# FFN down-projection: seven-product blocks turned into a generator and interleaved with the up-projection under a manual PE order, with the two-tile remainder moved to the end

A Trainium2 kernel in Tile, reviewed for correctness before it was run.

## The reference

~~~python
import jax, jax.numpy as jnp
from jax import lax
import numpy as np
D_MODEL = 1024
BATCH = 1
SEQ = 512
DEPTH = 2
N_HEADS = 8
D_NOPE = 64
D_ROPE = 32
D_QK = D_NOPE + D_ROPE
D_V = 64
Q_LORA = 256
KV_LORA = 128
ATTN_WIDTH = N_HEADS * D_V
ROPE_THETA = 10000.0
Q_BLOCK = 128
CONV_WIDTH = 512
CONV_K = 3
D_FF = 2816
FFN_CONV_K = 3
PLE_DIM = 256
EPS = 1e-6
SPLITS = (
    Q_LORA,
    Q_LORA + KV_LORA,
    Q_LORA + KV_LORA + D_ROPE,
    Q_LORA + KV_LORA + D_ROPE + CONV_WIDTH,
    Q_LORA + KV_LORA + D_ROPE + 2 * CONV_WIDTH,
    Q_LORA + KV_LORA + D_ROPE + 3 * CONV_WIDTH,
)
IN_COLS = SPLITS[-1] + 2 * D_MODEL
kernel_name = "hybrid_mla_shortconv_convffn_ple_encoder"
def rmsnorm(x, g):
    xf = x.astype(jnp.float32)
    y = xf * lax.rsqrt(jnp.mean(xf * xf, axis=-1, keepdims=True) + EPS)
    return (y * g.astype(jnp.float32)).astype(x.dtype)
def dwconv(u, w):
    c = u.shape[-1]
    k = w.shape[0]
    pad = (k - 1) // 2
    return lax.conv_general_dilated(
        u, w[:, None, :].astype(u.dtype), window_strides=(1,), padding=[(pad, pad)],
        dimension_numbers=("NWC", "WIO", "NWC"), feature_group_count=c)
def rope_tables(positions):
    inv = ROPE_THETA ** (-jnp.arange(0, D_ROPE, 2, dtype=jnp.float32) / D_ROPE)
    ang = positions.astype(jnp.float32)[..., None] * inv
    return jnp.cos(ang)[:, :, None, :], jnp.sin(ang)[:, :, None, :]
def apply_rope(t, cos, sin):
    tf = t.astype(jnp.float32)
    t1, t2 = jnp.split(tf, 2, axis=-1)
    out = jnp.concatenate([t1 * cos - t2 * sin, t2 * cos + t1 * sin], axis=-1)
    return out.astype(t.dtype)
def split_norm(t, g):
    return jnp.concatenate([rmsnorm(t[..., :D_NOPE], g[:D_NOPE]),
                            rmsnorm(t[..., D_NOPE:], g[D_NOPE:])], axis=-1)
def block_attention(q, k, v):
    b, s, h, _ = q.shape
    nq = s // Q_BLOCK
    qb = q.reshape(b, nq, Q_BLOCK, h, D_QK).transpose(1, 0, 2, 3, 4)
    scale = D_QK ** -0.5
    def one_block(qi):
        sc = jnp.einsum("bqhd,bkhd->bhqk", qi, k).astype(jnp.float32) * scale
        pr = jax.nn.softmax(sc, axis=-1).astype(v.dtype)
        return jnp.einsum("bhqk,bkhd->bqhd", pr, v)
    o = lax.map(one_block, qb)
    return o.transpose(1, 0, 2, 3, 4).reshape(b, s, h * D_V)
def setup_inputs(seed: int = 0) -> dict:
    key = jax.random.key(seed)
    ks = jax.random.split(key, 24)
    f32 = jnp.float32
    def nrm(k, shape, fan_in, scale=1.0):
        return jax.random.normal(k, shape, f32) * (scale * fan_in ** -0.5)
    def gain(k, shape):
        return 1.0 + 0.02 * jax.random.normal(k, shape, f32)
    offsets = jax.random.randint(ks[2], (BATCH, 1), 0, 4096, dtype=jnp.int32)
    positions = (offsets + jnp.arange(SEQ, dtype=jnp.int32)[None, :]).astype(jnp.int32)
    return {
        "x": jax.random.normal(ks[0], (BATCH, SEQ, D_MODEL), f32),
        "p": jax.random.normal(ks[1], (DEPTH, BATCH, SEQ, PLE_DIM), f32),
        "positions": positions,
        "w_in": nrm(ks[3], (DEPTH, D_MODEL, IN_COLS), D_MODEL),
        "b_gate": 0.01 * jax.random.normal(ks[4], (DEPTH, 2 * D_MODEL), f32),
        "g_mix": gain(ks[5], (DEPTH, D_MODEL)),
        "g_q_lat": gain(ks[6], (DEPTH, Q_LORA)),
        "w_uq": nrm(ks[7], (DEPTH, Q_LORA, N_HEADS * D_QK), Q_LORA),
        "g_kv_lat": gain(ks[8], (DEPTH, KV_LORA)),
        "w_ukv": nrm(ks[9], (DEPTH, KV_LORA, N_HEADS * (D_NOPE + D_V)), KV_LORA),
        "g_q_head": gain(ks[10], (DEPTH, D_QK)),
        "g_k_head": gain(ks[11], (DEPTH, D_QK)),
        "w_attn_up": nrm(ks[12], (DEPTH, ATTN_WIDTH, D_MODEL), ATTN_WIDTH),
        "w_conv": nrm(ks[13], (DEPTH, CONV_K, CONV_WIDTH), CONV_K),
        "w_conv_up": nrm(ks[14], (DEPTH, CONV_WIDTH, D_MODEL), CONV_WIDTH),
        "w_o": nrm(ks[15], (DEPTH, D_MODEL, D_MODEL), D_MODEL, 0.5),
        "g_ffn": gain(ks[16], (DEPTH, D_MODEL)),
        "w_up": nrm(ks[17], (DEPTH, D_MODEL, 2 * D_FF), D_MODEL),
        "w_ffn_conv": nrm(ks[18], (DEPTH, FFN_CONV_K, 2 * D_FF), FFN_CONV_K),
        "w_down": nrm(ks[19], (DEPTH, D_FF, D_MODEL), D_FF, 0.5),
        "g_ple": gain(ks[20], (DEPTH, D_MODEL)),
        "w_ple_gate": nrm(ks[21], (DEPTH, D_MODEL, D_MODEL), D_MODEL),
        "w_ple": nrm(ks[22], (DEPTH, PLE_DIM, D_MODEL), PLE_DIM, 0.5),
    }
def reference(x, p, positions, w_in, b_gate, g_mix, g_q_lat, w_uq, g_kv_lat, w_ukv,
              g_q_head, g_k_head, w_attn_up, w_conv, w_conv_up, w_o, g_ffn, w_up,
              w_ffn_conv, w_down, g_ple, w_ple_gate, w_ple):
    b, s, _ = x.shape
    cos, sin = rope_tables(positions)
    for i in range(DEPTH):
        h = rmsnorm(x, g_mix[i])
        z = h @ w_in[i]
        c_q, c_kv, k_r, cb, cc, cx, gates = jnp.split(z, SPLITS, axis=-1)
        q = (rmsnorm(c_q, g_q_lat[i]) @ w_uq[i]).reshape(b, s, N_HEADS, D_QK)
        kv = (rmsnorm(c_kv, g_kv_lat[i]) @ w_ukv[i]).reshape(b, s, N_HEADS, D_NOPE + D_V)
        k_nope, v = kv[..., :D_NOPE], kv[..., D_NOPE:]
        k_rope = jnp.broadcast_to(k_r[:, :, None, :], (b, s, N_HEADS, D_ROPE))
        k = jnp.concatenate([k_nope, k_rope], axis=-1)
        q = split_norm(q, g_q_head[i])
        k = split_norm(k, g_k_head[i])
        q = jnp.concatenate([q[..., :D_NOPE], apply_rope(q[..., D_NOPE:], cos, sin)], axis=-1)
        k = jnp.concatenate([k[..., :D_NOPE], apply_rope(k[..., D_NOPE:], cos, sin)], axis=-1)
        y_attn = block_attention(q, k, v)
        y_conv = cb * dwconv(cc * cx, w_conv[i])
        g = jax.nn.sigmoid((gates + b_gate[i]).astype(jnp.float32)).astype(x.dtype)
        g_a, g_c = g[..., :D_MODEL], g[..., D_MODEL:]
        merged = g_a * (y_attn @ w_attn_up[i]) + g_c * (y_conv @ w_conv_up[i])
        x = x + merged @ w_o[i]
        h = rmsnorm(x, g_ffn[i])
        u = dwconv(h @ w_up[i], w_ffn_conv[i])
        a, val = u[..., :D_FF], u[..., D_FF:]
        x = x + (jax.nn.silu(a) * val) @ w_down[i]
        h = rmsnorm(x, g_ple[i])
        pg = jax.nn.sigmoid((h @ w_ple_gate[i]).astype(jnp.float32)).astype(x.dtype)
        x = x + pg * (p[i] @ w_ple[i])
    return x
_drawn_inputs = setup_inputs
def setup_inputs(seed=0):
    import zlib
    import numpy as np
    out = dict(_drawn_inputs(seed))
    spreads = {}
    factors = {'b_gate': 8.0,
     'g_mix': 4.045,
     'g_q_lat': 8.0,
     'g_kv_lat': 8.0,
     'g_q_head': 8.0,
     'g_k_head': 8.0,
     'g_ffn': 5.259,
     'g_ple': 8.0}
    for name, (base, spread) in spreads.items():
        noise = np.random.default_rng([zlib.crc32(name.encode()), seed]).standard_normal(out[name].shape)
        drawn = base * np.exp(spread * noise) if base else spread * noise
        out[name] = __import__('jax').numpy.asarray(drawn.astype(out[name].dtype))
    for name, factor in factors.items():
        out[name] = (out[name] * factor).astype(out[name].dtype)
    return out
~~~

## The kernel before

This version passed the check below.

~~~python
import math
from contextlib import ExitStack
import numpy as np
import concourse.bass as bass
import concourse.tile as tile
from concourse import mybir
from concourse.masks import make_identity
from concourse._compat import with_exitstack
F32 = mybir.dt.float32
F32R = mybir.dt.float32r
BF16 = mybir.dt.bfloat16
I32 = mybir.dt.int32
AF = mybir.ActivationFunctionType
ALU = mybir.AluOpType
AX = mybir.AxisListType
P = 128
L = 2
S = 512
NT = S // P
D = 1024
KD = D // P
H = 8
DN = 64
DR = 32
DQK = DN + DR
DV = 64
QL = 256
KVL = 128
A1 = QL + KVL + DR
CW = 512
NC = CW // P
FF = 2816
NJ = FF // P
EPS = 1e-6
CHUNKS = ((0, 2), (2, 6), (6, 10), (10, 14), (14, 18), (18, 22))
HS = S // 2
MAGIC = 12582912.0
LAG1 = 2
LAG2 = 3
FILL = 50
def _turn_parts(e):
    from fractions import Fraction
    pi = Fraction(31415926535897932384626433832795028841971, 10**40)
    c = Fraction(2) ** e / (2 * pi)
    c -= math.floor(c)
    c1 = Fraction(round(c * 2**12), 2**12)
    c2 = Fraction(round((c - c1) * 2**24), 2**24)
    c3 = c - c1 - c2
    return float(c1), float(c2), float(np.float32(float(c3)))
@with_exitstack
def encoder_kernel(ctx, tc, x_in, pT, pos, inv, w_a1, w_z, w_g, w_uq, w_ukv, w_au, w_cu, w_o,
                   w_up, w_down, w_pg, w_ple, b_gate, g_norm, g_lat, g_nope, g_rope, w_conv,
                   w_fconv, out):
    nc = tc.nc
    cp = ctx.enter_context(tc.tile_pool(name="cp", bufs=1))
    wp = ctx.enter_context(tc.tile_pool(name="wp", bufs=5))
    tmp = ctx.enter_context(tc.tile_pool(name="tmp", bufs=2))
    sm = ctx.enter_context(tc.tile_pool(name="sm", bufs=4))
    ps = ctx.enter_context(tc.tile_pool(name="ps", bufs=2, space=bass.MemoryType.PSUM))
    xs = cp.tile([P, NT, D], F32, name="xs")
    hh = cp.tile([P, NT, KD, P], F32R, name="hh")
    hl = cp.tile([P, NT, KD, P], F32R, name="hl")
    ident = cp.tile([P, P], F32, name="ident")
    negh = cp.tile([P, 24], F32, name="negh")
    def psum(tag="mm"):
        return ps.tile([P, S], F32, tag=tag, name="ps_" + tag, bufs={"mm": 2, "av": 1, "sc": 2, "tp": 3}[tag])
    def weight(src, n=1024):
        raw = wp.tile([P, n], F32, tag="raw", name="raw", bufs=3)
        nc.sync.dma_start(raw, src)
        h = wp.tile([P, n], F32R, tag="wh", name="wh")
        lo = wp.tile([P, n], F32R, tag="wl", name="wl")
        nc.scalar.copy(h, raw)
        nc.vector.tensor_sub(lo, raw, h.bitcast(F32))
        return h, lo
    def mm3(o, st, mv, start, stop, more=False):
        nc.tensor.matmul(o, st[0], mv[0], start=start, stop=False, skip_group_check=more)
        nc.tensor.matmul(o, st[0], mv[1], start=False, stop=False, skip_group_check=more)
        nc.tensor.matmul(o, st[1], mv[0], start=False, stop=stop, skip_group_check=more)
    def split(hi, lo, src):
        nc.scalar.copy(hi, src)
        nc.vector.tensor_sub(lo, src, hi.bitcast(F32))
    def rsqrt_eps(ms, n):
        r = sm.tile([P, n], F32, tag=f"rs{n}", name=f"rs{n}")
        nc.gpsimd.tensor_scalar_add(ms, ms, EPS)
        nc.gpsimd.tensor_tensor(r, ms, negh[:, :n], ALU.pow)
        return r
    def load_x(t):
        nc.sync.dma_start(xs[:, t, :], x_in[t * P:(t + 1) * P, :])
    load_x(0)
    make_identity(nc, ident)
    nc.gpsimd.memset(negh, -0.5)
    def load_gain(l, i, pool):
        g = pool.tile([P, D], F32, tag="gbc", name="gbc", bufs=1)
        nc.sync.dma_start(g, g_norm[l, i:i + 1, :].broadcast_to([P, D]))
        return g
    def norm(t, g, pool):
        junk = pool.tile([P, D], BF16, tag="junk", name="junk", bufs=1)
        ms = sm.tile([P, 1], F32, tag="ms", name="ms")
        nc.scalar.activation(junk, xs[:, t, :], AF.Square, scale=1.0 / 32.0, accum_out=ms)
        r = rsqrt_eps(ms, 1)
        for half in range(2):
            c = slice(half * 512, half * 512 + 512)
            ht = pool.tile([P, 512], F32, tag="ht", name="ht", bufs=3)
            nc.vector.scalar_tensor_tensor(ht, xs[:, t, c], r, g[:, c], ALU.mult, ALU.mult)
            tp = psum("tp")
            for j in range(4):
                nc.tensor.transpose(tp[:, j * P:(j + 1) * P], ht[:, j * P:(j + 1) * P], ident)
            dst = (slice(None), t, slice(half * 4, half * 4 + 4), slice(None))
            split(hh[dst], hl[dst], tp.rearrange("p (j q) -> p j q", j=4))
    cosT = cp.tile([P, NT, 16], F32, name="cosT")
    sinT = cp.tile([P, NT, 16], F32, name="sinT")
    def rope_tables():
        V = nc.vector
        n = NT * 16
        with tc.tile_pool(name="rp", bufs=1) as rp:
            def T(nm):
                return rp.tile([P, n], F32, name=nm)
            def rint(o, a, scale=None):
                if scale is None:
                    V.tensor_scalar_add(o, a, MAGIC)
                else:
                    V.tensor_scalar(o, a, scale, MAGIC, ALU.mult, ALU.add)
                V.tensor_scalar_add(o, o, -MAGIC)
            posi = rp.tile([P, NT], I32, name="posi")
            nc.sync.dma_start(posi, pos)
            posf = rp.tile([P, NT], F32, name="posf")
            V.tensor_copy(posf, posi)
            invb = rp.tile([P, 16], F32, name="invb")
            nc.sync.dma_start(invb, inv.broadcast_to([P, 16]))
            ang, a0, a1, a2, r0 = T("ang"), T("a0"), T("a1"), T("a2"), T("r0")
            for t in range(NT):
                V.tensor_scalar_mul(ang[:, t * 16:(t + 1) * 16], invb, posf[:, t:t + 1])
            rint(a0, ang, 2.0 ** -20)
            V.scalar_tensor_tensor(r0, a0, -(2.0 ** 20), ang, ALU.mult, ALU.add)
            rint(a1, r0, 2.0 ** -9)
            V.scalar_tensor_tensor(r0, a1, -512.0, r0, ALU.mult, ALU.add)
            rint(a2, r0)
            V.tensor_sub(r0, r0, a2)
            s1, s2, s3, u, w = T("s1"), T("s2"), T("s3"), T("u"), T("w")
            V.tensor_scalar_mul(s3, r0, float(np.float32(1.0 / (2.0 * math.pi))))
            V.memset(s1, 0.0)
            V.memset(s2, 0.0)
            for a, e in ((a0, 20), (a1, 9), (a2, 0)):
                c1, c2, c3 = _turn_parts(e)
                V.tensor_scalar_mul(u, a, c1)
                rint(w, u)
                V.tensor_sub(u, u, w)
                V.tensor_add(s1, s1, u)
                V.scalar_tensor_tensor(s2, a, c2, s2, ALU.mult, ALU.add)
                V.scalar_tensor_tensor(s3, a, c3, s3, ALU.mult, ALU.add)
            rint(w, s1)
            V.tensor_sub(s1, s1, w)
            V.tensor_add(s2, s2, s3)
            for off, dst in ((0.0, sinT), (0.25, cosT)):
                V.scalar_tensor_tensor(u, s1, off, s2, ALU.add, ALU.add)
                rint(w, u)
                V.tensor_sub(u, u, w)
                nc.scalar.activation(dst.rearrange("p t d -> p (t d)"), u, AF.Sin,
                                     scale=float(np.float32(2.0 * math.pi * (1.0 - 2.0 ** -22))))
    def pool(name, l):
        cm = tc.tile_pool(name=f"{name}{l}", bufs=1, reuse_waits="tile")
        p = cm.__enter__()
        return p, lambda: cm.__exit__(None, None, None)
    def layer(l, first):
        wa = []
        if first:
            nrm, close_nrm = pool("nrm", l)
            g1 = load_gain(l, 0, nrm)
            for i in range(4):
                wa.append(weight(w_a1[l, i], 2 * A1))
                if i < 3:
                    load_x(i + 1)
                norm(i, g1, nrm)
            close_nrm()
        else:
            wa = [weight(w_a1[l, i], 2 * A1) for i in range(4)]
        mid, close_mid = pool("mid", l)
        mix, close_mix = pool("mix", l)
        lat_p, close_lat = pool("lat", l)
        glat = mix.tile([P, QL + KVL], F32, name="glat")
        nc.sync.dma_start(glat, g_lat[l:l + 1, :].broadcast_to([P, QL + KVL]))
        wu = []
        for i in range(2):
            raw = wp.tile([P, H * DQK], F32, tag="raw", name="raw", bufs=3)
            nc.sync.dma_start(raw, w_uq[l, i])
            w = tuple(lat_p.tile([P, H * DQK], F32R, name=f"wu{i}{n}") for n in "hl")
            split(w[0], w[1], raw)
            wu.append(w)
        wkv = weight(w_ukv[l])
        grope = mix.tile([P, 2, DR], F32, name="grope")
        nc.sync.dma_start(grope, g_rope[l:l + 1].broadcast_to([P, 2, DR]))
        gcol = mix.tile([P, 2], F32, name="gcol")
        nc.gpsimd.memset(gcol, 1.0)
        nc.sync.dma_start(gcol[:DN, :], g_nope[l])
        wcv = mix.tile([P, NC, 3], F32, name="wcv")
        nc.sync.dma_start(wcv, w_conv[l])
        bg = mid.tile([P, 16], F32, name="bg")
        nc.sync.dma_start(bg, b_gate[l])
        qcol = mix.tile([P, 1], F32, name="qcol")
        cg = mix.tile([P, 2, NT, DR], F32, name="cg")
        sg = mix.tile([P, 2, NT, DR], F32, name="sg")
        ycv = mid.tile([P, NC, S], F32, name="ycv")
        yat = mid.tile([P, NC, S], F32, name="yat")
        qc = mix.tile([P, NT, H, DQK], F32, name="qc")
        kc = mix.tile([P, NT, H, DQK], F32, name="kc")
        vv = mix.tile([P, NT, H, 2 * DV], F32R, name="vv")
        lq_h, lq_l, lkv = (lat_p.tile([P, NT, 2, P], F32R, name=n) for n in ("lq_h", "lq_l", "lkv"))
        krope = lat_p.tile([P, NT, DR], F32, name="krope")
        def tables():
            nc.vector.tensor_scalar(qcol, gcol[:, 0:1], gcol[:, 1:2], DQK ** -0.5, ALU.mult, ALU.mult)
            if first:
                rope_tables()
            for i in range(2):
                for tab, o in ((cosT, cg), (sinT, sg)):
                    for hf in range(2):
                        c = slice(hf * 16, hf * 16 + 16)
                        nc.gpsimd.tensor_tensor(o[:, i, :, c], tab,
                                                grope[:, i:i + 1, c].to_broadcast([P, NT, 16]), ALU.mult)
        def rope(o, src, i, t, nh, eng):
            c = cg[:, i, t:t + 1, :].to_broadcast([P, nh, DR])
            s = sg[:, i, t:t + 1, :].to_broadcast([P, nh, DR])
            A = sm.tile([P, nh, DR], F32, tag=f"ra{nh}", name="ra", bufs=1)
            B = sm.tile([P, nh, DR], F32, tag=f"rb{nh}", name="rb", bufs=1)
            eng.tensor_tensor(A, src, c, ALU.mult)
            eng.tensor_tensor(B, src, s, ALU.mult)
            nc.gpsimd.tensor_tensor(o[:, :, 0:16], A[:, :, 0:16], B[:, :, 16:32], ALU.subtract)
            nc.gpsimd.tensor_tensor(o[:, :, 16:32], A[:, :, 16:32], B[:, :, 0:16], ALU.add)
        def t2(nm):
            return tmp.tile([P, S], F32, tag="t2", name=nm, bufs=4)
        def ws(o, w, rhs, nk, width, off, cols=slice(0, S), ks=None):
            for k in range(nk) if ks is None else ks:
                c = slice(k * width + off, k * width + off + P)
                mm3(o, (w[0][:, c], w[1][:, c]), (rhs[0](k, cols), rhs[1](k, cols)), k == 0, k == nk - 1)
        def hsel(b):
            return lambda k, c: b[:, c.start // P:c.stop // P, k, :]
        hT = (hsel(hh), hsel(hl))
        hS = (lambda k, c: hh[:, c.start // P, k, :], lambda k, c: hl[:, c.start // P, k, :])
        lat_ = {}
        def latents(t):
            pa = psum("av" if t == 2 else "mm")
            for k in range(KD):
                wh, wl = wa[k // 2]
                c = slice((k % 2) * A1, (k % 2) * A1 + A1)
                mm3(pa[:, :A1], (hh[:, t, k, :], hl[:, t, k, :]), (wh[:, c], wl[:, c]), k == 0, k == KD - 1)
            junk = sm.tile([P, A1], BF16, tag="junkl", name="junkl", bufs=1)
            ms = sm.tile([P, 3], F32, tag="ms3", name="ms3")
            o = 0
            for i, n in enumerate((QL, KVL, DR)):
                nc.scalar.activation(junk[:, o:o + n], pa[:, o:o + n], AF.Square, scale=n ** -0.5,
                                     accum_out=ms[:, i:i + 1])
                o += n
            r = rsqrt_eps(ms, 3)
            lat = lat_p.tile([P, QL + KVL], F32, tag="lat", name="lat", bufs=2)
            nc.vector.scalar_tensor_tensor(lat[:, :QL], pa[:, :QL], r[:, 0:1], glat[:, :QL], ALU.mult, ALU.mult)
            nc.vector.scalar_tensor_tensor(lat[:, QL:], pa[:, QL:QL + KVL], r[:, 1:2], glat[:, QL:], ALU.mult, ALU.mult)
            nc.vector.tensor_scalar_mul(krope[:, t, :], pa[:, QL + KVL:A1], r[:, 2:3])
            lat_[t] = lat
        def latents_t(t):
            lat = lat_[t]
            tp = psum("tp")
            for j in range(3):
                nc.tensor.transpose(tp[:, j * P:(j + 1) * P], lat[:, j * P:(j + 1) * P], ident)
            split(lq_h[:, t], lq_l[:, t], tp[:, :2 * P].rearrange("p (j q) -> p j q", j=2))
            split(lkv[:, t, 0, :], lkv[:, t, 1, :], tp[:, 2 * P:3 * P])
        def heads(t):
            kr = sm.tile([P, 1, DR], F32, tag="kr", name="kr", bufs=2)
            rope(kr, krope[:, t:t + 1, :], 1, t, 1, nc.gpsimd)
            nc.scalar.copy(kc[:, t, :, DN:], kr.to_broadcast([P, H, DR]))
            pq = [psum("sc"), psum("sc")]
            for n in range(2):
                c = slice(n * 384, n * 384 + 384)
                for k in range(2):
                    mm3(pq[n][:, :384], (lq_h[:, t, k, :], lq_l[:, t, k, :]), (wu[k][0][:, c], wu[k][1][:, c]),
                        k == 0, k == 1)
            lk = (lkv[:, t, 0, :], lkv[:, t, 1, :])
            pk = psum("av")
            mm3(pk, lk, (wkv[0][:, :512], wkv[1][:, :512]), True, True)
            q6, q2 = qc[:, t, 0:6, :DN], qc[:, t, 6:8, :DN]
            kn = kc[:, t, :, :DN]
            qr = lat_p.tile([P, H, DR], F32, tag="qr", name="qr", bufs=2)
            nc.scalar.copy(q6, pq[0][:, :384].rearrange("p (h d) -> p h d", h=6))
            nc.scalar.copy(q2, pq[1][:, :P].rearrange("p (h d) -> p h d", h=2))
            nc.scalar.copy(qr, pq[1][:, P:384].rearrange("p (h d) -> p h d", h=H))
            nc.scalar.copy(kn, pk.rearrange("p (h d) -> p h d", h=H))
            pv = psum("tp")
            mm3(pv, lk, (wkv[0][:, 512:], wkv[1][:, 512:]), True, True)
            split(vv[:, t, :, :DV], vv[:, t, :, DV:], pv.rearrange("p (h d) -> p h d", h=H))
            sq = lat_p.tile([P, 1280], F32, tag="sq", name="sq", bufs=1)
            nc.scalar.activation(sq[:, :512].rearrange("p (h d) -> p h d", h=H), qc[:, t, :, :DN], AF.Square, scale=DN ** -0.5)
            nc.scalar.activation(sq[:, 512:1024].rearrange("p (h d) -> p h d", h=H), kn, AF.Square, scale=DN ** -0.5)
            nc.scalar.activation(sq[:, 1024:], qr.rearrange("p h d -> p (h d)"), AF.Square, scale=DR ** -0.5)
            ms = sm.tile([P, 24], F32, tag="ms24", name="ms24", bufs=2)
            nc.vector.tensor_reduce(ms[:, :16], sq[:, :1024].rearrange("p (h d) -> p h d", h=16), AX.X, ALU.add)
            nc.vector.tensor_reduce(ms[:, 16:], sq[:, 1024:].rearrange("p (h d) -> p h d", h=H), AX.X, ALU.add)
            r = rsqrt_eps(ms, 24)
            for v, o, n in ((qc[:, t, :, :DN], 0, DN), (kn, 8, DN), (qr, 16, DR)):
                nc.vector.tensor_tensor(v, v, r[:, o:o + H].unsqueeze(2).to_broadcast([P, H, n]), ALU.mult)
            rope(qc[:, t, :, DN:], qr, 0, t, H, nc.vector)
        def conv():
            for c in range(NC):
                pz = []
                for i in range(3):
                    w = weight(w_z[l, 3 * c + i])
                    o = psum()
                    for k in range(KD):
                        ws(o, w, hT, KD, P, 0, ks=(k,))
                        yield
                    pz.append(o)
                    if i == 0:
                        ccs = t2("ccs")
                        nc.scalar.copy(ccs, o)
                    if i == 1:
                        u = t2("u")
                        nc.vector.tensor_tensor(u, o, ccs, ALU.mult)
                        ac = t2("ac")
                        nc.vector.tensor_scalar_mul(ac, u, wcv[:, c, 1:2])
                        nc.vector.scalar_tensor_tensor(ac[:, 1:], u[:, :-1], wcv[:, c, 0:1], ac[:, 1:], ALU.mult, ALU.add)
                        nc.vector.scalar_tensor_tensor(ac[:, :-1], u[:, 1:], wcv[:, c, 2:3], ac[:, :-1], ALU.mult, ALU.add)
                nc.vector.tensor_tensor(ycv[:, c, :], pz[2], ac, ALU.mult)
        fill = conv()
        def pump(n):
            for _ in range(n):
                next(fill, None)
        region = tc.manual_schedule(engines={mybir.EngineType.PE})
        region.__enter__()
        latents(0)
        tables()
        latents(1)
        latents(2)
        latents_t(0)
        latents(3)
        latents_t(1)
        heads(0)
        latents_t(2)
        heads(1)
        pump(8)
        latents_t(3)
        heads(2)
        pump(10)
        heads(3)
        pump(27)
        close_lat()
        att, close_att = pool("att", l)
        def act(nm):
            return att.tile([P, 2, S], F32R, tag="act", name=nm, bufs=8)
        qk, pe_, pt_, po_ = {}, {}, {}, {}
        def qkt(h):
            for src, nm in ((qc, "q"), (kc, "k")):
                tp = psum("tp")
                for t in range(NT):
                    nc.tensor.transpose(tp[:DQK, t * P:(t + 1) * P], src[:, t, h, :], ident)
                a = act(nm + "T")
                if nm == "q":
                    nc.scalar.activation(a[:DQK, 0, :], tp[:DQK, :], AF.Copy, scale=qcol[:DQK, :])
                    nc.vector.scalar_tensor_tensor(a[:DQK, 1, :], tp[:DQK, :], qcol[:DQK, :],
                                                   a[:DQK, 0, :].bitcast(F32), ALU.mult, ALU.subtract)
                else:
                    split(a[:DQK, 0, :], a[:DQK, 1, :], tp[:DQK, :])
                qk[h, nm] = a
        def scores(h, t):
            qT, kT = qk[h, "q"], qk[h, "k"]
            tk = slice(t * P, (t + 1) * P)
            sc = psum("sc")
            mm3(sc, (qT[:DQK, 0, tk], qT[:DQK, 1, tk]), (kT[:DQK, 0, :], kT[:DQK, 1, :]), True, True)
            nm = sm.tile([P, 1], F32, tag="nm", name="nm")
            nc.vector.tensor_reduce(nm, sc, AX.X, ALU.max, negate=True)
            pe = att.tile([P, S], F32, tag="pe", name="pe", bufs=4)
            su = sm.tile([P, 1], F32, tag="su", name="su")
            nc.scalar.activation(pe, sc, AF.Exp, bias=nm, accum_out=su)
            ri = sm.tile([P, 1], F32, tag="ri", name="ri")
            nc.vector.reciprocal(ri, su)
            nc.scalar.mul(pe, pe, ri)
            pe_[h, t] = pe
        def values(h, t):
            half, q = t // 2, t % 2
            if q == 0:
                pt_[h, half] = [act(n).rearrange("p a b -> p (a b)").rearrange("p (k q) -> p k q", k=4)
                                for n in ("pth", "ptl")]
            pth, ptl = pt_[h, half]
            pe = pe_[h, t]
            tp = psum("tp")
            for k in range(4):
                nc.tensor.transpose(tp[:, k * P:(k + 1) * P], pe[:, k * P:(k + 1) * P], ident)
            c = slice(q * P, (q + 1) * P)
            split(pth[:, :, c], ptl[:, :, c], tp.rearrange("p (k q) -> p k q", k=4))
        def attend(h, half):
            pth, ptl = pt_[h, half]
            if half == 0:
                po_[h] = psum("av")
            po = po_[h]
            o = po[:, half * 256:half * 256 + 256]
            for k in range(4):
                nc.tensor.matmul(o, vv[:, k, h, :], pth[:, k, :], start=k == 0, stop=False)
                nc.tensor.matmul(o, vv[:, k, h, :], ptl[:, k, :], start=False, stop=k == 3)
            if half == 0:
                return
            yl = att.tile([DV, S], F32, tag="yl", name="yl", bufs=1)
            nc.scalar.copy(yl, po[DV:, :])
            b = (h % 2) * DV
            nc.vector.tensor_tensor(yat[b:b + DV, h // 2, :], po[:DV, :], yl, ALU.add)
        qkt(0)
        pump(5)
        steps = [(h, t) for h in range(H) for t in range(NT)]
        slots = 3 * len(steps)
        left = 12 * KD - FILL
        done = [0, 0]
        def spread():
            done[0] += 1
            n = min(left, done[0] * left // slots)
            pump(n - done[1])
            done[1] = n
        for i in range(len(steps) + LAG2):
            if i < len(steps):
                h, t = steps[i]
                scores(h, t)
                spread()
            if LAG1 <= i < len(steps) + LAG1:
                values(*steps[i - LAG1])
                spread()
            if LAG2 <= i and steps[i - LAG2][1] % 2:
                attend(steps[i - LAG2][0], steps[i - LAG2][1] // 2)
            spread()
            if i < len(steps) and t == 1 and h + 1 < H:
                qkt(h + 1)
        close_att()
        region.__exit__(None, None, None)
        pump(1000)
        close_mix()
        mg, close_mg = pool("mg", l)
        ya = mg.tile([P, 2, NC, S], F32R, name="ya")
        yc = mg.tile([P, 2, NC, S], F32R, name="yc")
        me = mg.tile([P, 2, KD, S], F32R, name="me")
        for c in range(NC):
            split(yc[:, 0, c, :], yc[:, 1, c, :], ycv[:, c, :])
        for c in range(NC):
            split(ya[:, 0, c, :], ya[:, 1, c, :], yat[:, c, :])
        yaT = (lambda k, c: ya[:, 0, k, c], lambda k, c: ya[:, 1, k, c])
        ycT = (lambda k, c: yc[:, 0, k, c], lambda k, c: yc[:, 1, k, c])
        for m in range(KD):
            gs = []
            for i in range(2):
                w = weight(w_g[l, 2 * m + i])
                o = psum()
                ws(o, w, hT, KD, P, 0)
                g = t2("g")
                nc.scalar.activation(g, o, AF.Sigmoid, bias=bg[:, i * KD + m:i * KD + m + 1])
                gs.append(g)
            if m % 2 == 0:
                wau = weight(w_au[l, m // 2])
                wcu = weight(w_cu[l, m // 2])
            oc = psum("sc")
            ws(oc, wcu, ycT, NC, 256, (m % 2) * P)
            nc.vector.tensor_tensor(gs[1], gs[1], oc, ALU.mult)
            oa = psum("sc")
            ws(oa, wau, yaT, NC, 256, (m % 2) * P)
            nc.vector.tensor_tensor(gs[0], gs[0], oa, ALU.mult)
            nc.vector.tensor_tensor(gs[0], gs[0], gs[1], ALU.add)
            split(me[:, 0, m, :], me[:, 1, m, :], gs[0])
        def proj(lhs, ks, ws_, after, tags):
            for n in range(2):
                wt = [weight(ws_[n * (KTOT // 2) + k // 2]) for k in ks if k % 2 == 0]
                for t in range(NT):
                    tk = slice(t * P, (t + 1) * P)
                    o = psum(tags[t % len(tags)])
                    for i, k in enumerate(ks):
                        wh, wl = wt[i // 2]
                        c = slice((i % 2) * 512, (i % 2) * 512 + 512)
                        mm3(o, (lhs[0](k, tk), lhs[1](k, tk)), (wh[:, c], wl[:, c]), i == 0, i == len(ks) - 1)
                    after(t, n, o)
        def combos(pool, v):
            a11, a12, a21, a22 = v[:, 0, :HS], v[:, 1, :HS], v[:, 0, HS:], v[:, 1, HS:]
            s = pool.tile([P, 4, HS], F32, tag="ss", name="ss", bufs=2)
            g = nc.gpsimd
            g.tensor_tensor(s[:, 0], a21, a22, ALU.add)
            g.tensor_tensor(s[:, 2], a11, a21, ALU.subtract)
            g.tensor_tensor(s[:, 1], s[:, 0], a11, ALU.subtract)
            g.tensor_tensor(s[:, 3], a12, s[:, 1], ALU.subtract)
            h, lo = (pool.tile([P, 7, HS], F32R, tag="gt", name=n, bufs=8) for n in ("ah", "al"))
            split(h[:, 0:2], lo[:, 0:2], v[:, :, :HS])
            split(h[:, 2], lo[:, 2], a22)
            split(h[:, 3:], lo[:, 3:], s)
            return h, lo
        def wsplit(raw):
            h = wp.tile([P, 1024], F32R, tag="wh", name="wh")
            lo = wp.tile([P, 1024], F32R, tag="wl", name="wl")
            split(h, lo, raw)
            return h, lo
        def seven(pool, ops, blocks, add, done, tags):
            b11, b12, b21, b22 = (pool.tile([P, 1024], F32, tag="rawd", name=n, bufs=5)
                                  for n in ("b11", "b12", "b21", "b22"))
            for i, b in ((2, b21), (0, b11), (1, b12), (3, b22)):
                nc.sync.dma_start(b, blocks[i])
            t3 = pool.tile([P, 1024], F32, tag="rawd", name="t3", bufs=5)
            g = nc.gpsimd
            w21 = wsplit(b21)
            w11 = wsplit(b11)
            g.tensor_tensor(t3, b22, b12, ALU.subtract)
            g.tensor_tensor(b12, b12, b11, ALU.subtract)
            wt1 = wsplit(b12)
            g.tensor_tensor(b11, b11, t3, ALU.add)
            wt2 = wsplit(b11)
            g.tensor_tensor(b21, b21, b11, ALU.subtract)
            def product(o, a, w, first):
                for tt in range(2):
                    tk = slice(tt * P, (tt + 1) * P)
                    for i, (h, lo) in enumerate(ops):
                        c = slice(i * 512, i * 512 + 512)
                        mm3(o[tt], (h[:, a, tk], lo[:, a, tk]), (w[0][:, c], w[1][:, c]),
                            first and i == 0, i == len(ops) - 1, not first)
            def out(o, rows, n):
                for tt in range(2):
                    add(2 * rows + tt, n, o[tt])
            r2 = [psum(tags[2]), psum(tags[3])]
            product(r2, 1, w21, True)
            out(r2, 0, 0)
            r1 = [psum(tags[0]), psum(tags[1])]
            product(r1, 0, w11, True)
            out(r1, 0, 0)
            r3 = [psum(tags[2]), psum(tags[3])]
            product(r3, 3, wt1, True)
            out(r3, 1, 1)
            product(r1, 4, wt2, False)
            out(r1, 0, 1)
            w22 = wsplit(b22)
            product(r3, 6, w22, False)
            out(r3, 0, 1)
            done(0)
            done(1)
            wt3 = wsplit(t3)
            product(r1, 5, wt3, False)
            out(r1, 1, 1)
            wt4 = wsplit(b21)
            product(r1, 2, wt4, False)
            out(r1, 1, 0)
            done(2)
            done(3)
        def residual(t, n, o):
            c = slice(n * 512, n * 512 + 512)
            nc.vector.tensor_tensor(xs[:, t, c], xs[:, t, c], o, ALU.add)
        g2 = load_gain(l, 1, mg)
        KTOT = KD
        def after_o(t, n, o):
            residual(t, n, o)
            if n == 1:
                norm(t, g2, mg)
        proj((lambda k, c: me[:, 0, k, c], lambda k, c: me[:, 1, k, c]), range(KD), w_o[l], after_o, ("mm", "sc"))
        close_mg()
        close_mid()
        ff, close_ff = pool("ff", l)
        wfc = ff.tile([P, 2 * NJ, 3], F32, name="wfc")
        nc.sync.dma_start(wfc, w_fconv[l])
        def taps(i, o):
            a = t2("fa")
            nc.scalar.activation(a, o, AF.Copy, scale=wfc[:, i, 1:2])
            nc.vector.scalar_tensor_tensor(a[:, 1:], o[:, :-1], wfc[:, i, 0:1], a[:, 1:], ALU.mult, ALU.add)
            nc.vector.scalar_tensor_tensor(a[:, :-1], o[:, 1:], wfc[:, i, 2:3], a[:, :-1], ALU.mult, ALU.add)
            return a
        NE = 3
        ew = [weight(w_up[l, i]) for i in range(NE)]
        eo = [psum("sc" if i % 2 else "mm") for i in range(NE)]
        for hf in range(2):
            c = slice(hf * 256, hf * 256 + 256)
            for i in range(NE):
                ws(eo[i][:, c], ew[i], hT, KD, P, 0, c)
        g3 = load_gain(l, 2, ff)
        def gated(j, v):
            av = []
            for i in (2 * j, 2 * j + 1):
                if i < NE:
                    o = eo[i]
                else:
                    w = weight(w_up[l, i])
                    o = psum("sc" if i % 2 else "mm")
                    ws(o, w, hT, KD, P, 0)
                a = taps(i, o)
                if i % 2 == 0:
                    nc.scalar.activation(a, a, AF.Silu)
                av.append(a)
            nc.vector.tensor_tensor(v[:, j % 2, :], av[0], av[1], ALU.mult)
        for c, (j0, j1) in enumerate(CHUNKS):
            ops = []
            for j in range(j0, j1, 2):
                v = ff.tile([P, 2, S], F32, tag="gv", name="gv", bufs=2)
                gated(j, v)
                gated(j + 1, v)
                if c:
                    ops.append(combos(ff, v))
                else:
                    gh, gl = (ff.tile([P, 2, S], F32R, tag="gt", name=n, bufs=8) for n in ("gh", "gl"))
                    split(gh, gl, v)
            last = j1 == NJ
            if c:
                seven(ff, ops, w_down[l, 4 * c - 2:4 * c + 2], residual,
                      (lambda t: norm(t, g3, ff)) if last else (lambda t: None),
                      ("mm", "mm", "sc", "sc") if last else ("tp", "tp", "tp", "av"))
            else:
                KTOT = 2
                proj((lambda k, q: gh[:, k, q], lambda k, q: gl[:, k, q]), range(2), w_down[l], residual, ("tp",))
        ph = ff.tile([P, 2, S], F32R, tag="gt", name="ph", bufs=8)
        pl = ff.tile([P, 2, S], F32R, tag="gt", name="pl", bufs=8)
        raw = wp.tile([P, 1024], F32, tag="raw", name="raw", bufs=3)
        nc.sync.dma_start(raw, pT[l])
        split(ph, pl, raw.rearrange("p (k s) -> p k s", k=2))
        pw = [ff.tile([P, D], F32, tag="gt", name="pw", bufs=8) for t in range(NT)]
        KTOT = 2
        def after_pw(t, n, o):
            nc.scalar.copy(pw[t][:, n * 512:n * 512 + 512], o)
        proj((lambda k, c: ph[:, k, c], lambda k, c: pl[:, k, c]), range(2), w_ple[l], after_pw, ("av",))
        KTOT = KD
        def after_pg(t, n, o):
            c = slice(n * 512, n * 512 + 512)
            s = t2("s")
            nc.scalar.activation(s, o, AF.Sigmoid)
            nc.vector.tensor_tensor(s, s, pw[t][:, c], ALU.mult)
            nc.vector.tensor_tensor(xs[:, t, c], xs[:, t, c], s, ALU.add)
            if l == L - 1:
                nc.sync.dma_start(out[t * P:(t + 1) * P, c], xs[:, t, c])
            elif n == 1:
                norm(t, gn, ff)
        if l < L - 1:
            gn = load_gain(l + 1, 0, ff)
        proj(hS, range(KD), w_pg[l], after_pg, ("mm", "sc"))
        close_ff()
    for l in range(L):
        layer(l, l == 0)
def _ktile(w, kk):
    l, k, n = w.shape
    return w.reshape(l, k // (kk * P), kk, P, n).transpose(0, 1, 3, 2, 4)
def _layout(i):
    f = {n: np.asarray(a) for n, a in i.items()}
    w_in = f["w_in"]
    o_cb, o_cc, o_cx, o_g = A1, A1 + CW, A1 + 2 * CW, A1 + 3 * CW
    def mtiles(w):
        l, k, n = w.shape
        return w.reshape(l, k // P, P, n // P, P).transpose(0, 3, 2, 1, 4)
    def interleave(*ws):
        return np.stack([mtiles(w) for w in ws], 2)
    def halves(w):
        l, k, n = w.shape
        return w.reshape(l, k // 256, 2, P, 2, 512).transpose(0, 4, 1, 3, 2, 5).reshape(l, k // 128, P, 1024)
    z = interleave(w_in[:, :, o_cc:o_cx], w_in[:, :, o_cx:o_g], w_in[:, :, o_cb:o_cc])
    g = interleave(w_in[:, :, o_g:o_g + D], w_in[:, :, o_g + D:])
    uq = f["w_uq"].reshape(L, QL, H, DQK)
    uq = np.concatenate([uq[..., :DN].reshape(L, QL, H * DN), uq[..., DN:].reshape(L, QL, H * DR)], -1)
    ukv = f["w_ukv"].reshape(L, KVL, H, 2, 64).transpose(0, 1, 3, 2, 4).reshape(L, KVL, 1024)
    def up2(w):
        l, k, n = w.shape
        return w.reshape(l, k // P, P, n // 256, 256).transpose(0, 3, 2, 1, 4).reshape(l, n // 256, P, 1024)
    def quads(w):
        l, k, n = w.shape
        w = w.reshape(l, k // 512, 2, 2, P, 2, 512)
        return w.transpose(0, 1, 3, 5, 4, 2, 6).reshape(l, k // 128, P, 1024)
    down = f["w_down"]
    up = interleave(f["w_up"][:, :, :FF], f["w_up"][:, :, FF:])
    fc = f["w_ffn_conv"].reshape(L, 3, 2, NJ, P).transpose(0, 4, 3, 2, 1).reshape(L, P, 2 * NJ, 3)
    res = {
        "x": f["x"][0],
        "pT": f["p"][:, 0].transpose(0, 2, 1).reshape(L, 2, P, S).transpose(0, 2, 1, 3).reshape(L, P, 1024),
        "pos": f["positions"].reshape(NT, P).T.astype(np.int32),
        "inv": (np.float32(10000.0) ** (-np.arange(0, DR, 2, dtype=np.float32) / np.float32(DR)))[None],
        "w_a1": _ktile(w_in[:, :, :A1], 2).reshape(L, 4, P, 2 * A1),
        "w_z": z.reshape(L, 12, P, 1024),
        "w_g": g.reshape(L, 16, P, 1024),
        "w_uq": uq.reshape(L, 2, P, H * DQK),
        "w_ukv": ukv,
        "w_au": up2(f["w_attn_up"]),
        "w_cu": up2(f["w_conv_up"]),
        "w_o": halves(f["w_o"]),
        "w_up": up.reshape(L, 2 * NJ, P, 1024),
        "w_down": np.concatenate([halves(down[:, :256]), quads(down[:, 256:])], 1),
        "w_pg": halves(f["w_ple_gate"]),
        "w_ple": halves(f["w_ple"]),
        "b_gate": f["b_gate"].reshape(L, 16, P).transpose(0, 2, 1),
        "g_norm": np.stack([f["g_mix"], f["g_ffn"], f["g_ple"]], 1),
        "g_lat": np.concatenate([f["g_q_lat"], f["g_kv_lat"]], 1),
        "g_nope": np.stack([f["g_q_head"][:, :DN], f["g_k_head"][:, :DN]], 2),
        "g_rope": np.stack([f["g_q_head"][:, DN:], f["g_k_head"][:, DN:]], 1),
        "w_conv": f["w_conv"].reshape(L, 3, NC, P).transpose(0, 3, 2, 1),
        "w_fconv": fc,
    }
    return {n: np.ascontiguousarray(a) for n, a in res.items()}
def kernel(**inputs):
    import concourse.bacc as _bacc
    import concourse.tile as _tile
    from concourse import mybir as _mybir
    from concourse.bass_utils import run_bass_kernel_spmd as _run
    nc = _bacc.Bacc("TRN2", target_bir_lowering=False, num_devices=1, dynamic_dma_scratch_size=1024)
    arrays, args = {}, []
    for name, a in _layout(inputs).items():
        arrays[f"in_{name}_dram"] = a
        args.append(nc.dram_tensor(f"in_{name}_dram", a.shape, _mybir.dt.from_np(a.dtype), kind="ExternalInput").ap())
    args.append(nc.dram_tensor("out_0_dram", (S, D), _mybir.dt.float32, kind="ExternalOutput").ap())
    with _tile.TileContext(nc, schedule_with_timeline_sim=True) as tc:
        encoder_kernel(tc, *args)
    r = _run(nc, [arrays], core_ids=[0])
    return r.results[0]["out_0_dram"].reshape(1, S, D)
~~~

## The change

The seven-product (Winograd) down-projection of each four-tile FFN quad used to run as one burst after that quad's up-projection. It becomes a generator whose eight pieces are stepped between the up-projections of the next quad, so weight splits and GPSIMD differences have time to finish before the tensor engine needs them. A manual schedule on PE fixes that interleaving. The plain two-tile remainder moves from first to last, where its `after_d` also runs the PLE norm, and `w_down` is repacked to match.

~~~diff
--- before.py
+++ after.py
@@ -31,9 +31,9 @@
 NC = CW // P
 FF = 2816
 NJ = FF // P
 EPS = 1e-6
-CHUNKS = ((0, 2), (2, 6), (6, 10), (10, 14), (14, 18), (18, 22))
+NQ = NJ // 4
 HS = S // 2
 MAGIC = 12582912.0
 LAG1 = 2
 LAG2 = 3
@@ -484,23 +484,20 @@
             h = wp.tile([P, 1024], F32R, tag="wh", name="wh")
             lo = wp.tile([P, 1024], F32R, tag="wl", name="wl")
             split(h, lo, raw)
             return h, lo
-        def seven(pool, ops, blocks, add, done, tags):
-            b11, b12, b21, b22 = (pool.tile([P, 1024], F32, tag="rawd", name=n, bufs=5)
+        def seven(ops, blocks):
+            b11, b12, b21, b22 = (ff.tile([P, 1024], F32, tag="rawd", name=n, bufs=5)
                                   for n in ("b11", "b12", "b21", "b22"))
             for i, b in ((2, b21), (0, b11), (1, b12), (3, b22)):
                 nc.sync.dma_start(b, blocks[i])
-            t3 = pool.tile([P, 1024], F32, tag="rawd", name="t3", bufs=5)
+            t3 = ff.tile([P, 1024], F32, tag="rawd", name="t3", bufs=5)
             g = nc.gpsimd
             w21 = wsplit(b21)
             w11 = wsplit(b11)
             g.tensor_tensor(t3, b22, b12, ALU.subtract)
             g.tensor_tensor(b12, b12, b11, ALU.subtract)
-            wt1 = wsplit(b12)
-            g.tensor_tensor(b11, b11, t3, ALU.add)
-            wt2 = wsplit(b11)
-            g.tensor_tensor(b21, b21, b11, ALU.subtract)
+            yield
             def product(o, a, w, first):
                 for tt in range(2):
                     tk = slice(tt * P, (tt + 1) * P)
                     for i, (h, lo) in enumerate(ops):
@@ -508,33 +505,39 @@
                         mm3(o[tt], (h[:, a, tk], lo[:, a, tk]), (w[0][:, c], w[1][:, c]),
                             first and i == 0, i == len(ops) - 1, not first)
             def out(o, rows, n):
                 for tt in range(2):
-                    add(2 * rows + tt, n, o[tt])
-            r2 = [psum(tags[2]), psum(tags[3])]
+                    residual(2 * rows + tt, n, o[tt])
+            r2 = [psum("tp"), psum("tp")]
             product(r2, 1, w21, True)
             out(r2, 0, 0)
-            r1 = [psum(tags[0]), psum(tags[1])]
+            g.tensor_tensor(b11, b11, t3, ALU.add)
+            wt1 = wsplit(b12)
+            yield
+            r1 = [psum("tp"), psum("av")]
             product(r1, 0, w11, True)
             out(r1, 0, 0)
-            r3 = [psum(tags[2]), psum(tags[3])]
+            g.tensor_tensor(b21, b21, b11, ALU.subtract)
+            wt2 = wsplit(b11)
+            yield
+            r3 = [psum("tp"), psum("tp")]
             product(r3, 3, wt1, True)
             out(r3, 1, 1)
+            w22 = wsplit(b22)
+            yield
             product(r1, 4, wt2, False)
             out(r1, 0, 1)
-            w22 = wsplit(b22)
+            wt3 = wsplit(t3)
+            yield
             product(r3, 6, w22, False)
             out(r3, 0, 1)
-            done(0)
-            done(1)
-            wt3 = wsplit(t3)
+            wt4 = wsplit(b21)
+            yield
             product(r1, 5, wt3, False)
             out(r1, 1, 1)
-            wt4 = wsplit(b21)
+            yield
             product(r1, 2, wt4, False)
             out(r1, 1, 0)
-            done(2)
-            done(3)
         def residual(t, n, o):
             c = slice(n * 512, n * 512 + 512)
             nc.vector.tensor_tensor(xs[:, t, c], xs[:, t, c], o, ALU.add)
         g2 = load_gain(l, 1, mg)
@@ -562,11 +565,16 @@
             c = slice(hf * 256, hf * 256 + 256)
             for i in range(NE):
                 ws(eo[i][:, c], ew[i], hT, KD, P, 0, c)
         g3 = load_gain(l, 2, ff)
-        def gated(j, v):
+        work = []
+        def step(n=1):
+            for _ in range(n):
+                if work and next(work[0], work) is work:
+                    work.pop(0)
+        def gated(j, v, steps=(1, 1)):
             av = []
-            for i in (2 * j, 2 * j + 1):
+            for i, n in zip((2 * j, 2 * j + 1), steps):
                 if i < NE:
                     o = eo[i]
                 else:
                     w = weight(w_up[l, i])
@@ -575,28 +583,35 @@
                 a = taps(i, o)
                 if i % 2 == 0:
                     nc.scalar.activation(a, a, AF.Silu)
                 av.append(a)
+                step(n)
             nc.vector.tensor_tensor(v[:, j % 2, :], av[0], av[1], ALU.mult)
-        for c, (j0, j1) in enumerate(CHUNKS):
+        region = tc.manual_schedule(engines={mybir.EngineType.PE})
+        region.__enter__()
+        for c in range(NQ):
             ops = []
-            for j in range(j0, j1, 2):
+            for j in range(4 * c, 4 * c + 4, 2):
                 v = ff.tile([P, 2, S], F32, tag="gv", name="gv", bufs=2)
                 gated(j, v)
                 gated(j + 1, v)
-                if c:
-                    ops.append(combos(ff, v))
-                else:
-                    gh, gl = (ff.tile([P, 2, S], F32R, tag="gt", name=n, bufs=8) for n in ("gh", "gl"))
-                    split(gh, gl, v)
-            last = j1 == NJ
-            if c:
-                seven(ff, ops, w_down[l, 4 * c - 2:4 * c + 2], residual,
-                      (lambda t: norm(t, g3, ff)) if last else (lambda t: None),
-                      ("mm", "mm", "sc", "sc") if last else ("tp", "tp", "tp", "av"))
-            else:
-                KTOT = 2
-                proj((lambda k, q: gh[:, k, q], lambda k, q: gl[:, k, q]), range(2), w_down[l], residual, ("tp",))
+                ops.append(combos(ff, v))
+            step(2)
+            work.append(seven(ops, w_down[l, 4 * c:4 * c + 4]))
+            step()
+        v = ff.tile([P, 2, S], F32, tag="gv", name="gv", bufs=2)
+        gated(4 * NQ, v, (1, 2))
+        gated(4 * NQ + 1, v, (2, 0))
+        gh, gl = (ff.tile([P, 2, S], F32R, tag="gt", name=n, bufs=8) for n in ("gh", "gl"))
+        split(gh, gl, v)
+        step(10)
+        region.__exit__(None, None, None)
+        def after_d(t, n, o):
+            residual(t, n, o)
+            if n == 1:
+                norm(t, g3, ff)
+        KTOT = 2
+        proj((lambda k, q: gh[:, k, q], lambda k, q: gl[:, k, q]), range(2), w_down[l, 4 * NQ:], after_d, ("mm", "sc"))
         ph = ff.tile([P, 2, S], F32R, tag="gt", name="ph", bufs=8)
         pl = ff.tile([P, 2, S], F32R, tag="gt", name="pl", bufs=8)
         raw = wp.tile([P, 1024], F32, tag="raw", name="raw", bufs=3)
         nc.sync.dma_start(raw, pT[l])
@@ -666,9 +681,9 @@
         "w_au": up2(f["w_attn_up"]),
         "w_cu": up2(f["w_conv_up"]),
         "w_o": halves(f["w_o"]),
         "w_up": up.reshape(L, 2 * NJ, P, 1024),
-        "w_down": np.concatenate([halves(down[:, :256]), quads(down[:, 256:])], 1),
+        "w_down": np.concatenate([quads(down[:, :512 * NQ]), halves(down[:, 512 * NQ:])], 1),
         "w_pg": halves(f["w_ple_gate"]),
         "w_ple": halves(f["w_ple"]),
         "b_gate": f["b_gate"].reshape(L, 16, P).transpose(0, 2, 1),
         "g_norm": np.stack([f["g_mix"], f["g_ffn"], f["g_ple"]], 1),
~~~

## The check

The check is the build for the chip, then a run in the instruction-level simulator with its race detector on. The run must end, and the outputs must be finite and agree with the reference within bounds. The ways it can end:

A. it passes
B. a data race: two accesses to the same memory (SBUF, PSUM or DRAM) that nothing orders, a PSUM bank conflict among them
C. a semaphore race: a wait that different increments can meet, or an increment or clear that is not ordered with a wait and can change what the wait sees
D. deadlock or hang: instructions wait on each other for ever, whether the build finds the cycle, the simulator stops, or the run times out
E. NaN or inf turns up in an output or on the way
F. wrong values: finite, but they differ from the reference by more than the check allows
G. a read of memory that was never written or still holds another tile's data, or an access out of bounds
H. the build refuses the kernel: no space, an operand or instruction that the hardware rules do not allow, or a check of the builder such as low-precision accumulation
I. the chip stops the program with an error

## The review, before the run

**Step counts.** `seven` has seven yields, so eight `next` calls; the eighth returns the sentinel and pops it. Each quad appends its generator and runs piece 1. The next quad's eight `step(1)` calls run pieces 2–8 and leave one spare, and `step(2)` does nothing. The tail gives 1+2+2+0 steps, pieces 2–6, and `step(10)` runs 7 and 8. Every product is issued before `proj(... after_d ...)`, and two generators never overlap.

**PSUM slots (tp 3, av 1, mm 2, sc 2).** `r2` takes two tp and ends with its `out`. `r1` takes tp and av and lives to the end. `r3` takes two tp. The peak is three tp and one av, which fits exactly. Inside the region `gated` uses only mm and sc, and `norm`, the other tp user, comes after the region. This peak is the tightest count.

**Accumulation in `r1` and `r3`.** They are read by `residual`, then extended with `start=False`. The Trainium skill's PSUM page says a `first_mm` matmul clears written-bits across its bank, so a foreign start in that bank would destroy the sum. Each tile owns a full bank until its last access, so the added up-projection matmuls touch other banks. Tile orders the Vector read before the next PE write.

**Slots of `wh`/`wl` (5).** Live sets in code order are w21,w11; w11,wt1; wt1,wt2; wt2,w22; w22,wt3; wt3,wt4. Adding one up weight gives three. In the tail's double steps the peak is also at most three.

**`rawd` (5).** Four blocks plus `t3` fill it. The next quad's DMAs come after the previous generator has ended, so all five can be released.

**`gt` (8).** Four tiles are held by the running `seven`, and the next quad's first `combos` adds two. The old four retire at step 7, before the second `combos`. At the end there are four plus `gh`,`gl`; later come `ph`,`pl` and four `pw`.

**Other tags.** `t2` holds two of four across a step. `gv` and `ss` are unchanged.

**Deadlock.** Code order fits every tag, tiles of a tag are first written in code order, and the manual PE order is code order. The earliest unfinished instruction can therefore always get its slot. `eo` is written before the region and depends on nothing inside it.

**GPSIMD in-place updates.** `b12 - b11` follows the split of `b11` into `w11`. `b11 += t3` follows the read of the old `b11`. `b21 -= b11` follows both `w21` and the new `b11`. `wt2`, `wt3` and `wt4` get the same values as before: b11+b22−b12, b22−b12 and b21−T2. Tile tracks these dependencies.

**Product mapping.** P1 and P2 go to block (0,0) and P5 to (1,1). P1+P6 and P5+P3 go to (0,1), U3 to (1,1), and U3 plus the negated-T4 product to (1,0). This is correct and unchanged.

**Layout.** `quads(down[:, :2560])` yields 20 blocks, four per quad, read as `4 * c:4 * c + 4`. The row tile is 4c+2a+b, matching `ops[a]` and `v[:, j % 2]`. `halves` of the last 256 rows adds blocks 20 and 21. With `KTOT = 2`, `ws_[n]` reads `w_down[l, 20 + n]`, for j = 20 and 21.

**`xs`, `hh`, `hl`.** `after_d` calls `norm` only at `n == 1`, after every residual for that t. Its writes to `hh`/`hl` follow all up-projection reads in code order, and Tile tracks that hazard.

**Python scoping.** `ff` and `residual` are bound before any generator runs. `steps` is a parameter of `gated`. `CHUNKS` has no user left. `ops` is a new list for each quad.

**Space and numerics.** The ff pool keeps the same tags, buffer counts and maximum sizes. There are still five Winograd quads and one direct pair, so only the summation order changes.

**Least trusted place.** The three tp banks, with `r1` held across yields under a fixed PE order. The count closes it.

Chances: A 0.89, B 0.01, C 0.01, D 0.04, E 0.005, F 0.02, G 0.01, H 0.01, I 0.005.
Forecast: A.

## The result

The version passed the check. It also gave the right result on a Trainium2 chip.

## Why

The shown evidence is two passing versions and one chip run that gave the right result. No run with a part left out is shown, so the reasons below come from the code, and each "slip" was not run.

**Three tp banks and one av bank.** `r2 = [psum("tp"), psum("tp")]` is finished by `out(r2, 0, 0)` in piece 2. `r1 = [psum("tp"), psum("av")]` starts in piece 3 and is last read in piece 8. `r3 = [psum("tp"), psum("tp")]` starts in piece 4. The peak is three tp and one av, exactly what `psum` allows. Inside the region `gated` takes only mm and sc, so the interleaved up-projections never compete for these slots.

A slip would be to give `r1` two tp banks. `r3` in piece 4 would then need a fourth tp slot. The holder `r1` is released only after products later in the same fixed PE order, so the earlier waiter could never proceed.

**Sums kept open across yields.** `product` sets start only where `first and i == 0`. `r1` and `r3` are read by `residual`, then extended with start false. Foreign matmuls now run between those pieces, but each tile from `psum` is `[P, S]` in float32, one full bank. The Trainium skill's page "PSUM — Partial Sum Buffer" says that a start clears written-bits only in the output's own bank and quadrants, and that the closing flag has no observable effect. The open sums therefore survive. Had an up-projection shared a bank with `r1`, its matmuls would have destroyed the sum.

**Every piece is issued.** `seven` has seven yields, hence eight pieces. Each quad runs piece 1 after `work.append`. The next quad's eight single steps run pieces 2 to 8, with one call to spare. For the last quad, `(1, 2)` and `(2, 0)` run pieces 2 to 6, and `step(10)` runs 7 and 8. Without that drain, `out(r1, 1, 1)` and `out(r1, 1, 0)` of the last quad would be missing: finite wrong values in row tiles 2 and 3, with no read of unwritten memory to give it away.

**Norm after the last addition.** `after_d` calls `norm` at `n == 1`, and its `proj` follows `step(10)` in code order. Tile then orders each read of `xs` after every residual for that t, and each write of `hh` and `hl` after the up-projections that read them.

**In-place differences.** `b12 - b11` is written after `w11 = wsplit(b11)` and before `b11 + t3`. `b21 - b11` comes after that. Moving `b11 + t3` above the `b12` subtraction would put a wrong operand into `wt1`.

**Buffers across generators.** `rawd` has five slots, all used by one `seven`. The next generator starts only after the previous one has ended, so the slots can all be released. `gt` holds four old tiles plus two from the first new `combos`. Even with the second pair the total is eight of eight. `ops` is a new list per quad and is passed as an argument, so a suspended generator keeps its own operands.

**Repacked weights.** `quads(down[:, :512 * NQ])` gives 20 blocks, read four per quad. `halves` adds blocks 20 and 21, read through `w_down[l, 4 * NQ:]` with `KTOT = 2`. Changing only one side would have paired activations with the wrong rows.

The evidence does not settle whether the interleaving saves time, how near the result lies to the error bound, or the order chosen on the engines outside the manual region.

## On a chip

A simulator pass leaves open whether the open partial sums in `r1` and `r3` and the bank-by-bank separation of PE writes from Vector reads hold on silicon; the skill's PSUM page says that one group's start clearing another group's written-bits gives wrong numbers with no error. The Trainium2 run gave the right result, which closes this for that run only.

## The review in hindsight

The forecast was right. Two counts decided it: the peak of "three tp and one av, which fits exactly", and the trace of eight pieces against the steps of each quad and of the tail. The first rules out a slot cycle on tp and av, the second rules out a product that is never issued.

One statement is too narrow: "so only the summation order changes". The number of quads and the single direct pair are the same, but the membership moved. Tiles 0 and 1 were direct and now go through the seven products; tiles 20 and 21 were in the last quad and are now direct. Rounding therefore changes inside the products too, not only in the order of adding. `quads(down[:, :512 * NQ])` beside the old `halves(down[:, :256])` shows it. It did not change the outcome of the check.

## What to carry to other kernels

When a burst of work is cut into a generator and interleaved, count its pieces against every step call, the final drain included, because a piece that is never run can leave finite wrong values. Then count each tag's live slots inside every piece and across every yield, in the fixed engine order, with the foreign work added. Check that a sum held open across a yield has its PSUM bank to itself. If tiles are regrouped, check the packing and the read offsets together.
